# A change to a kernel

A Trainium2 kernel in Tile. Each change is traced through the code before it is run; then its result is given, and at the end why.

## The inputs

From the reference program:

~~~python
D_MODEL = 1024
BATCH = 1
SEQ = 256
DEPTH = 1
SSM_GROUP = 16
SSM_STATE = 64
SSM_WIDTH = D_MODEL // 2
SSM_GROUPS = SSM_WIDTH // SSM_GROUP
HEAD_DIM = 64
N_HEADS = D_MODEL // HEAD_DIM
N_KV = N_HEADS // 4
HPG = N_HEADS // N_KV
ATTN_WIDTH = N_HEADS * HEAD_DIM
KV_WIDTH = N_KV * HEAD_DIM
CMP_BLOCK = 32
CMP_STRIDE = 16
CMP_HIDDEN = 4 * HEAD_DIM
SLC_BLOCK = 64
SLC_TOPK = 16
WINDOW = 512
Q_CHUNK = 64
FORCED_SCORE = 1e4
IN_WIDTH = ATTN_WIDTH + 6 * KV_WIDTH + 3 * N_HEADS + SSM_WIDTH + 2 * D_MODEL
N_GROUPS = 4
EXP_PER_GROUP = 8
N_EXPERTS = N_GROUPS * EXP_PER_GROUP
TOPK_IN_GROUP = 2
D_EXPERT = D_MODEL // 4
MOE_BLOCK = 128
EPS = 1e-6
NEG = -1e30
GRID_W = 64
CTX_LEN = 256
NA_HEADS = 8
NA_WIN_R = 8
NA_WIN_C = 16
GQA_HEADS = 8
GQA_KV_HEADS = 2
Q_BLOCK = 128
ROPE_THETA = 10000.0
N_EXPERTS_2 = 32
TOP_K = 4
D_FF = D_MODEL
SWIGLU_LIMIT = 7.0
SWIGLU_ALPHA = 1.702
EXPERT_BLOCK = 128
NORM_EPS = 1e-6
NA_WIDTH = NA_HEADS * HEAD_DIM
IN_COLS = sum(IN_SPLITS)
def setup_inputs(seed=0):
    out = dict(first_inputs(seed))
    for name, value in second_inputs(seed + 1).items():
        if name != "x":
            out[name + "_2"] = value
    return out
def setup_inputs(seed=0):
    import zlib
    import numpy as np
    out = dict(_drawn_inputs(seed))
    spreads = {}
    factors = {'ada_b': 2.86,
     'norm1_g': 8.0,
     'ssm_lam_re': 8.0,
     'ssm_lam_im': 3.211,
     'ssm_log_dt': 3.302,
     'ssm_b_re': 4.525,
     'ssm_b_im': 6.224,
     'ssm_c_re': 5.281,
     'ssm_c_im': 4.282,
     'nsa_cmp_pos': 8.0,
     'norm2_g': 2.701,
     'moe_b_group': 8.0,
     'moe_b_expert': 7.041,
     'g_pre_mix_2': 2.766,
     'g_post_ffn_2': 4.008,
     'rpb_2': 4.691,
     'g_qnorm_2': 4.212,
     'g_knorm_2': 6.384,
     'b_router_2': 3.074,
     'b_gu_2': 8.0,
     'b_dn_2': 8.0}
    for name, (base, spread) in spreads.items():
        noise = np.random.default_rng([zlib.crc32(name.encode()), seed]).standard_normal(out[name].shape)
        drawn = base * np.exp(spread * noise) if base else spread * noise
        out[name] = __import__('jax').numpy.asarray(drawn.astype(out[name].dtype))
    for name, factor in factors.items():
        out[name] = (out[name] * factor).astype(out[name].dtype)
    return out
~~~

## The kernel

This version passes the check below. Parts that the changes do not touch are left out, as marked.

~~~python
import math
from collections import deque
from contextlib import ExitStack
import numpy as np
import concourse.bass as bass
import concourse.bacc as bacc
import concourse.tile as tile
from concourse import mybir
from concourse.bass import ds
from concourse.bass_utils import run_bass_kernel_spmd
F32 = mybir.dt.float32
I32 = mybir.dt.int32
# ... lines 13 to 15 left out
AX = mybir.AxisListType
PSUM = bass.MemoryType.PSUM
P = 128
D = 1024
# ... lines 20 to 70 left out
        self.tiles = {}
# ... lines 72 to 105 left out
def _body(tc, nc, a, off, es, stop, dump):
    V, S, G, PE = nc.vector, nc.scalar, nc.gpsimd, nc.tensor
    cst = es.enter_context(tc.tile_pool(name="cst", bufs=1, reuse_waits="tile"))
    psum = es.enter_context(tc.tile_pool(name="psum", bufs=1, space=PSUM))
    sm = es.enter_context(tc.tile_pool(name="sm", bufs=4, reuse_waits="tile"))
    def ps(tag, bufs, name=None):
# ... lines 112 to 216 left out
    x1 = cst.tile([P, 2, D], F32, name="x1")
# ... lines 218 to 225 left out
    pp = stp.enter_context(tc.tile_pool(name="pp", bufs=1, side="right", reuse_waits="tile"))
# ... lines 227 to 237 left out
    cx = pp.tile([P, 2, D], F32, name="cx")
# ... lines 239 to 297 left out
        pt = mmps()
# ... lines 299 to 315 left out
        S.activation(th, src, AF.Tanh, scale=0.5)
        h = sm.tile([P, 8], F32, name="hx")
        V.tensor_scalar(h, src, 0.5, None, op0=ALU.mult)
# ... lines 319 to 329 left out
    def mod_rows(key, lhs, pool=None):
        w = ring.get(key).rearrange("p (c f) -> p c f", c=8)
        pt = mmps()
# ... lines 333 to 337 left out
        S.copy(rows, pt)
        return rows
    def pick(pt, h, rows, sel=None):
# ... lines 341 to 350 left out
        pt = trps()
# ... lines 352 to 368 left out
    def expand(cols, dst, space=mmps):
        dv = dst.rearrange("q (p c) -> q c p", c=8)
        for h in range(2):
            pt = space()
            for c in range(4):
                PE.matmul(pt[:, P * c:P * c + P], bcast(cols[:, 4 * h + c:4 * h + c + 1], [P, P]), ident, start=True, stop=True)
            S.copy(dv[:, 4 * h:4 * h + 4], pt.rearrange("q (c p) -> q c p", c=4))
# ... lines 376 to 387 left out
    def rstd_from(ss, dst):
        V.tensor_tensor(ss[:, 0:1], ss[:, 0:1], ss[:, 1:2], op=ALU.add)
        V.tensor_scalar(ss[:, 0:1], ss[:, 0:1], 1.0 / D, 1e-6, op0=ALU.mult, op1=ALU.add)
        G.tensor_tensor(dst, ss[:, 0:1], mhalf, op=ALU.pow)
    def transposed(xn, dst, scale=None, shift=None):
        xv = xn.rearrange("t n (p c) -> t n c p", c=8)
        for cp in range(4):
# ... lines 395 to 398 left out
            if scale is None:
                S.copy(dst[:, 2 * cp:2 * cp + 2, :], pt.rearrange("p (c t) -> p c t", c=2))
# ... lines 401 to 411 left out
    def exact_exp(dst, src, shape, tag):
        def tl(nm, dt=F32):
            return pp.tile(shape, dt, name=f"{tag}_{nm}")
        y, kk, f, q, ki = tl("y"), tl("k"), tl("f"), tl("q"), tl("ki", I32)
# ... lines 416 to 425 left out
        V.tensor_tensor(q, q, f, op=ALU.mult)
        V.tensor_scalar(kk, kk, 127.0, None, op0=ALU.add)
        V.tensor_copy(ki, kk)
        V.tensor_scalar(ki, ki, 23, None, op0=ALU.logical_shift_left)
        V.scalar_tensor_tensor(dst, q, 1.0, ki.bitcast(F32), op0=ALU.add, op1=ALU.mult)
    def sincos(sin_dst, cos_dst, turns, tmp):
        V.tensor_scalar(tmp, turns, MAGIC, -MAGIC, op0=ALU.add, op1=ALU.add)
        V.tensor_tensor(turns, turns, tmp, op=ALU.subtract)
        tp = float(np.float32(2 * math.pi) * np.float32(1 - 2.0 ** -23))
        S.activation(sin_dst, turns, AF.Sin, scale=tp)
        V.scalar_tensor_tensor(tmp, turns, -1.0, turns, op0=ALU.mult, op1=ALU.max)
        S.activation(cos_dst, tmp, AF.Sin, scale=-tp, bias=halfpi[:tmp.shape[0]])
# ... lines 438 to 476 left out
    def scan_weights():
# ... lines 478 to 490 left out
        for j in range(2):
# ... lines 492 to 494 left out
            S.copy(BT[:, :, j, :], pt.rearrange("p (b q) -> p b q", b=4))
# ... lines 496 to 510 left out
    pt = trps()
# ... lines 512 to 514 left out
    g2 = mod_rows(("ada", 1, 0), cs, pp)
# ... lines 516 to 519 left out
    pick(pt1, 0, g2)
# ... lines 521 to 526 left out
    def proj_T(w, c0, pt, o=0, x=None, n=8):
# ... lines 528 to 530 left out
    def proj(w, c0, ncol, pt, n_t, x=None):
# ... lines 532 to 540 left out
    for b in range(4):
# ... lines 542 to 544 left out
        if b % 2 == 1:
            S.copy(uT[:, b - 1:b + 1, :], pt.rearrange("p (b t) -> p b t", b=2))
# ... lines 547 to 561 left out
        V.tensor_scalar(sq, sq, 0.044715, 1.0, op0=ALU.mult, op1=ALU.add)
        V.tensor_tensor(sq, sq, src, op=ALU.mult)
        S.activation(sq, sq, AF.Tanh, scale=math.sqrt(2.0 / math.pi))
        V.tensor_scalar(sq, sq, 0.5, 0.5, op0=ALU.mult, op1=ALU.add)
        V.tensor_tensor(dst, sq, src, op=ALU.mult)
    def scan_block(b):
        py = ps("o", 1)
# ... lines 569 to 597 left out
    def project_kv(br):
        w = wv("kv%d" % (br + 1))
        pt = mmps()
# ... lines 601 to 603 left out
        for s in range(2):
            (S.copy if s else V.tensor_copy)(kz[64 * s:64 * s + 64, br].rearrange("p (g s) t -> p s g t", g=2)[:, s],
                                             pv[64 * s:64 * s + 64])
        pt = mmps()
# ... lines 608 to 610 left out
        S.copy(vt[:, :, br, :], pt.rearrange("p (n f) -> p n f", n=2))
        ring.done()
    def project_q(gp):
        w = wv(("q", gp))
        for i2 in range(2):
# ... lines 616 to 622 left out
            S.copy(qT[:, 4 * gp + 2 * i2:4 * gp + 2 * i2 + 2, :], pt.rearrange("p (b t) -> p b t", b=2))
# ... lines 624 to 633 left out
    pt = trps()
# ... lines 635 to 646 left out
    msc = psn.tile([P, D], F32, tag="st0", name="msc")
    w = wv("kv0")
    for kv in range(2):
        pt = mmps()
# ... lines 651 to 653 left out
        for gp in range(2):
            for s in range(2):
                for r in range(2):
                    (S.copy if r else V.tensor_copy)(kx[64 * r:64 * r + 64, kv, 2 * gp + s, :], pv[64 * s:64 * s + 64, gp, r, :])
# ... lines 658 to 677 left out
    pt = trps()
# ... lines 679 to 681 left out
    S.copy(hT2[:, :, :P], pt[:, :T].rearrange("p (c q) -> p c q", c=2))
    pt = trps()
# ... lines 684 to 691 left out
    pt = trps()
# ... lines 693 to 701 left out
    pt = mmps()
# ... lines 703 to 706 left out
    V.tensor_scalar(gts, gts, 0.5, 0.5, op0=ALU.mult, op1=ALU.add)
# ... lines 708 to 719 left out
    for n in range(2):
        pt = ps("sc", 2)
# ... lines 722 to 729 left out
        V.tensor_reduce(mx, pn, axis=AX.X, op=ALU.max)
# ... lines 731 to 733 left out
        V.tensor_reduce(su, pn, axis=AX.X, op=ALU.add)
# ... lines 735 to 739 left out
    for g2 in range(2):
        pt = trps()
        for gg in range(2):
            for n in range(2):
                PE.transpose(pt[:, 256 * gg + 128 * n:256 * gg + 128 * n + 128],
                             pcm[:, n, 4 * (2 * g2 + gg):4 * (2 * g2 + gg) + 4, :].rearrange("p h n -> p (h n)"), ident)
        S.copy(pcT[:, 2 * g2:2 * g2 + 2, :], pt.rearrange("p (g t) -> p g t", g=2))
    attnT = pm.tile([P, 8, T], F32, name="attnT")
    for blk in range(8):
        gp, i = divmod(blk, 4)
        po = ps("o", 1)
        for s in range(2):
# ... lines 752 to 754 left out
            for br in range(2):
# ... lines 756 to 775 left out
                S.copy(eT, pt2[:, :384])
# ... lines 777 to 809 left out
        pt = mmps()
# ... lines 811 to 814 left out
        V.tensor_scalar(th, th, 0.5, 0.5, op0=ALU.mult, op1=ALU.add)
# ... lines 816 to 820 left out
        pt = mmps()
# ... lines 822 to 826 left out
    g1b = sta.enter_context(tc.tile_pool(name="pg1", bufs=1, reuse_waits="tile")).tile([P, D], F32, name="g1b")
# ... lines 828 to 852 left out
    nx1 = cst.tile([1, 8], I32, name="nx1")
    big1 = cst.tile([1, 1], I32, name="big1")
    def rs(shape, name, dt=F32):
        return pr.tile(shape, dt, name=name)
    def token_columns(n, xr):
        xv = x1[:, n].rearrange("t (p c) -> t c p", c=8)
        for h in range(2):
# ... lines 860 to 862 left out
            (S.copy if h else V.tensor_copy)(xr[:, 4 * h:4 * h + 4, :], pt.rearrange("p (c t) -> p c t", c=4))
    def logits(xr, wA):
        F = wA.shape[2]
        pt = mmps()
# ... lines 867 to 872 left out
        pt = trps()
# ... lines 874 to 889 left out
        pt = mmps()
# ... lines 891 to 949 left out
    def extra_blocks1():
        V.tensor_copy(cnt1, pcnt1)
        V.tensor_reduce(qm, cnt1[0:1, :].rearrange("p (q e) -> p q e", e=4), axis=AX.X, op=ALU.max)
        V.tensor_scalar(qm, qm, 1.0, -1.0, op0=ALU.max, op1=ALU.add)
        V.tensor_copy(nx1, qm)
        V.tensor_scalar(nx1, nx1, 5, None, op0=ALU.arith_shift_right)
        V.tensor_reduce(big1, nx1, axis=AX.X, op=ALU.max)
# ... lines 957 to 964 left out
    acc = p1.tile([P, 2, D], F32, name="acc")
    g2b = p1.tile([P, D], F32, name="g2b")
    pw1 = w1s.enter_context(tc.tile_pool(name="pw1", bufs=1, reuse_waits="tile"))
# ... lines 968 to 978 left out
    def gather1(q, slots, tag, sT=None, between=None):
# ... lines 980 to 1005 left out
        pt = trps()
# ... lines 1007 to 1010 left out
        S.copy(sT, pt[:, :T].rearrange("p (c s) -> p c s", c=2))
# ... lines 1012 to 1027 left out
    def turn1(act, aT):
        pt = trps()
# ... lines 1030 to 1032 left out
        S.copy(aT, pt[:, :T].rearrange("p (c s) -> p c s", c=2))
    def down1(q, aT, sT, first, tag, each=None):
        pds = []
        for h in range(2):
            pd = mmps() if not tag else trps() if h else xps()
            pds.append(pd)
            for c in range(2):
                for j in range(4):
                    w = ring.get(("dn1", 4 * q + j // 2 * 2)).rearrange("p (j c f) -> p j c f", j=2, c=2)
                    PE.matmul(pd[32 * j:32 * j + 32, :], aT[:, c, 32 * j:32 * j + 32], w[:, j % 2, c, 512 * h:512 * h + 512],
# ... lines 1043 to 1067 left out
    def head_norm(pv, nh, grow, dst, pool, tag, scale=1.0):
# ... lines 1069 to 1071 left out
        V.tensor_reduce(ss, sq, axis=AX.X, op=ALU.add)
# ... lines 1073 to 1077 left out
    def ctx0():
        w = wv(("ctx", 0))
        for b2 in range(2):
# ... lines 1081 to 1083 left out
            S.copy(kac[:, 2 * b2:2 * b2 + 2, :], pt.rearrange("p (b t) -> p b t", b=2))
        ring.done()
    def ctx1():
        w = wv(("ctx", 1))
        for n in range(2):
            pt = mmps()
            proj(w, 0, 512, pt, n, x=hcT)
            S.copy(vac[:, n], pt)
        ring.done()
    def ctx2():
        w = ring.get(("ctx", 2))[:, :2048].rearrange("p (c f) -> p c f", c=8)
        for n in range(2):
            pt = mmps()
            proj(w, 0, 256, pt, n, x=hcT)
            S.copy(vbc[:, n], pt[:, P:T])
# ... lines 1099 to 1102 left out
            S.copy(kbc[:, P * n:P * n + P], pt[:, :P])
        ring.done()
    def beyond1():
        more = nc.values_load(big1, min_val=0, max_val=7, skip_runtime_bounds_check_because="at most 256 tokens")
        with tc.If(more > 1):
            with tc.tile_pool(name="pf1", bufs=1, side="right", reuse_waits="tile") as pf:
# ... lines 1109 to 1111 left out
                for n in range(2):
                    hTf = pw1.tile([P, 8, P], F32, tag="xTx", name="hTf")
                    all_tokens(pf.tile([P, 2 * D], F32, tag="wg", name="xnf")[:, :D], rstd2, A2, sh2[:, :, 0], n, hTf)
                    with tc.For_i(0, 32, 1) as e:
                        for f in range(2):
                            wg = pf.tile([P, 8, 2, P], F32, tag="wg", name="wg")
                            wd = pf.tile([P, D], F32, tag="wd", name="wd")
# ... lines 1119 to 1130 left out
                            S.copy(avT, pt[:, :P])
                            for h in range(2):
                                pd = mmps()
                                PE.matmul(pd, avT, wd[:, 512 * h:512 * h + 512], start=True, stop=True)
                                o = acc[:, n, 512 * h:512 * h + 512]
                                gd = pf.tile([P, 512], F32, tag="fgd", name="fgd")
                                V.tensor_tensor(gd, pd, g2b[:, 512 * h:512 * h + 512], op=ALU.mult)
# ... lines 1138 to 1147 left out
    for q in range(8):
        if q == 2:
# ... lines 1150 to 1152 left out
            pcx = cxo.enter_context(tc.tile_pool(name="pcx", bufs=1, side="right", reuse_waits="tile"))
            kac = pcx.tile([P, 4, T], F32, tag="kac", name="kac")
            vac = pcx.tile([P, 2, 512], F32, tag="vac", name="vac")
            kvbc = pcx.tile([P, 2, T], F32, tag="kvbc", name="kvbc")
# ... lines 1157 to 1162 left out
        if q == 5:
            fgb = phc.tile([P, 2, D], F32, tag="hc", name="fgb")[:, 0]
# ... lines 1165 to 1167 left out
        sTx = pw1.tile([P, 2, P], F32, tag="sTx", name="sTx")
        nv = nc.values_load(nx1[0:1, q:q + 1], min_val=0, max_val=7, skip_runtime_bounds_check_because="at most 256 tokens")
        def extras():
            with tc.If(nv > 0):
                turn1(act1(up1(q, gather1(q, iota[:, 32:64], "x", sTx)[0], "x"), "x"), aTx)
        if q > 0:
            extras()
        act = act1(up1(q, xT, "", True) if q else pg[0], "")
        if q == 0:
            extras()
# ... lines 1178 to 1180 left out
        aT = pw1.tile([P, 2, P], F32, tag="aT", name="aT")
        turn1(act, aT)
        if q < 7:
            down1(q, aT, sT, q == 0, "")
        with tc.If(nv > 0):
            down1(q, aTx, sTx, False, "x")
        if q == 7:
            down1(q, aT, sT, False, "", finish_half)
# ... lines 1189 to 1196 left out
    for n in range(2):
        V.tensor_tensor(ssq[:, n, 0:1], ssq[:, n, 0:1], ssq[:, n, 1:2], op=ALU.add)
        V.tensor_scalar(rr[:, n, 0:1], ssq[:, n, 0:1], 1.0 / D, 1e-6, op0=ALU.mult, op1=ALU.add)
        V.tensor_scalar(rr[:, n, 1:2], ssq[:, n, 2:3], ssq[:, n, 3:4], 1.0 / D, op0=ALU.add, op1=ALU.mult)
# ... lines 1201 to 1238 left out
    for b2 in range(2):
        pt = mmps()
        for b in range(2):
            proj_T(w, 128 * (2 * b2 + b), pt, 256 * b, x=hT)
        S.copy(kaT[:, 2 * b2:2 * b2 + 2, :], pt.rearrange("p (b t) -> p b t", b=2))
# ... lines 1244 to 1248 left out
        pt = mmps()
# ... lines 1250 to 1257 left out
    for n in range(2):
        pt = mmps()
        proj(w, 0, 512, pt, n, x=hT)
        S.copy(va[:, n], pt)
# ... lines 1262 to 1281 left out
    for n in range(2):
        pt = mmps()
        proj(w, 0, 256, pt, n, x=hT)
        S.copy(vb[:, n], pt[:, P:T])
# ... lines 1286 to 1294 left out
        pt = mmps()
        proj(w, 0, 512, pt, n, x=hT)
# ... lines 1297 to 1303 left out
    def heads_to_columns():
        for n in range(2):
            pt = trps()
            PE.transpose(pt[:, :P], krs[n].rearrange("p h d -> p (h d)"), ident)
            for s in range(2):
                S.copy(kbz[64 * s:64 * s + 64, s, P * n:P * n + P], pt[64 * s:64 * s + 64, :P])
        for n in range(2):
# ... lines 1311 to 1313 left out
            S.copy(qbT[:, :, P * n:P * n + P], pt.rearrange("p (i t) -> p i t", i=4))
# ... lines 1315 to 1317 left out
    def finish(e, su, n, vals, out, s):
        V.reciprocal(su, su)
        V.tensor_scalar(e, e, su, None, op0=ALU.mult)
# ... lines 1321 to 1324 left out
        S.copy(eT, pt2)
        for j in range(4):
            PE.matmul(out, vals[j], eT[:, P * j:P * j + P], start=(j == 0), stop=(j == 3), tile_position=(0, 64 * s))
    def att_a(b):
        po = ps("o", 1)
        for s in range(2):
            h = 2 * b + s
            for n in range(2):
# ... lines 1333 to 1341 left out
                V.tensor_reduce(mx[:, 1:2], pt[:, T:], axis=AX.X, op=ALU.max)
# ... lines 1343 to 1348 left out
                vals = [(va if j < 2 else vac)[:, j % 2, 64 * h:64 * h + 64] for j in range(4)]
                finish(e, su[:, 0:1], n, vals, po[64 * s:64 * s + 64, P * n:P * n + P], s)
        V.tensor_copy(oaT[:, b, :].rearrange("p (n t) -> p n t", n=2), backwards(po[:, :T].rearrange("p (n t) -> p n t", n=2)))
    def att_b(b):
        po = ps("o", 1)
        for s in range(2):
            h = 2 * b + s
            g, i = divmod(h, 4)
            for n in range(2):
# ... lines 1358 to 1363 left out
                V.tensor_reduce(mx[:, 0:1], pt, axis=AX.X, op=ALU.max)
# ... lines 1365 to 1382 left out
    gtb = pk.tile([P, D], F32, name="gtb")
# ... lines 1384 to 1414 left out
    y = pk.tile([P, 2, D], F32, name="y2")
# ... lines 1416 to 1421 left out
    xrs = [pcx.tile([P, 8, P], F32, tag=("kac", "vac")[n], name="xr2") for n in range(2)]
    w = wv(("wo2", 0))
    w_ = wv(("wo2", 1))
    def mixed2(n, j, between=None):
        pt = mmps()
        for c in range(8):
            PE.matmul(pt, sg[:, c, 128 * n:128 * n + 128], (w, w_)[j][:, c, :], start=(c == 0), stop=(c == 7))
            if c == 4 and between is not None:
                between()
        V.tensor_tensor(y[:, n, 512 * j:512 * j + 512], pt, gtb[:, 512 * j:512 * j + 512], op=ALU.mult)
        S.activation(ps("o", 1), pt, AF.Square, accum_out=ssy[:, n, j:j + 1])
    def added2(n):
        rstd_from(ssy[:, n], ry[:, n:n + 1])
        for h in range(2):
            o = slice(512 * h, 512 * h + 512)
            V.scalar_tensor_tensor(x1[:, n, o], y[:, n, o], ry[:, n:n + 1], x1[:, n, o], op0=ALU.mult, op1=ALU.add)
            square_half(ss4, n, h)
    mixed2(0, 0)
    mixed2(1, 0)
    ring.done()
    mixed2(0, 1)
    added2(0)
    mixed2(1, 1, lambda: token_columns(0, xrs[0]))
    ring.done()
    lt = logits(xrs[0], wA2)
    rstd_from(ss4[:, 0], r4[:, 0:1])
    added2(1)
    token_columns(1, xrs[1])
    rstd_from(ss4[:, 1], r4[:, 1:2])
    b2s.close()
    if stop == "x3":
        nc.sync.dma_start(dump["x1"], x1)
        return
    ringx = es.enter_context(tc.tile_pool(name="ringx", bufs=NR3, reuse_waits="tile"))
    ring.add(ringx, NR3)
    p2 = es.enter_context(tc.tile_pool(name="p2", bufs=1, reuse_waits="tile"))
    acc = phc.tile([P, 2, D], F32, tag="hc", name="acc2")
    W2 = p2.tile([P, 2, 32], F32, name="W2")
    posm2 = p2.tile([P, 2, 32], F32, name="posm2")
    cnt2 = p2.tile([P, 32], F32, name="cnt2")
    nx2 = p2.tile([1, 32], I32, name="nx2")
    bgu = pcx.tile([P, 512], F32, tag="kvbc", name="bgu")
    bdn = p2.tile([64, 512], F32, name="bdn")
    G.dma_start(bgu, a["b_gu_2"][0].rearrange("e (q f) -> (e q) f", q=4))
    G.dma_start(bdn, a["b_dn_2"][0].rearrange("e (q f) -> (e q) f", q=2))
    r2 = es.enter_context(ExitStack())
    pr = r2.enter_context(tc.tile_pool(name="pr2", bufs=1, side="right", reuse_waits="tile"))
    lg2 = pr.tile([P, 2, 32], F32, name="lg2")
    M2 = pr.tile([P, 2, 32], F32, name="M2")
    t8s = []
    ohs = sm.tile([P, 512], F32, tag="modrows", bufs=1, name="oh4")[:, :256].rearrange("p (n k e) -> p n k e", n=2, k=4)
    for n in range(2):
        t8 = pr.tile([P, 8], F32, tag="u8", bufs=2, name="u8")
        i8 = pr.tile([P, 8], U32, tag="j8", bufs=2, name="j8")
        f8 = pr.tile([P, 8], F32, tag="f8", bufs=2, name="f8_")
        oh = ohs[:, n]
        if n:
            lt = logits(xrs[1], wA2)
        V.scalar_tensor_tensor(lg2[:, n], lt, r4[:, n:n + 1], cb2, op0=ALU.mult, op1=ALU.add)
        V.max(t8, lg2[:, n])
        V.max_index(i8, t8, lg2[:, n])
        V.tensor_copy(f8, i8)
        V.tensor_tensor(oh, bcast(iota[:, None, 0:32], [P, 4, 32]), bcast(f8[:, 0:4, None], [P, 4, 32]), op=ALU.is_equal)
        V.tensor_reduce(M2[:, n], oh.rearrange("p k e -> p e k"), axis=AX.X, op=ALU.add)
        t8s.append(t8)
    pcnt2 = slots_of(M2, posm2)
    def weights2():
        for n in range(2):
            t8, oh = t8s[n], ohs[:, n]
            sc = pr.tile([P, 8], F32, tag="sc8", bufs=2, name="sc8")
            V.tensor_scalar(sc[:, 5:6], t8[:, 0:1], -1.0, None, op0=ALU.mult)
            S.activation(sc[:, 0:4], t8[:, 0:4], AF.Exp, bias=sc[:, 5:6], accum_out=sc[:, 4:5])
            V.reciprocal(sc[:, 4:5], sc[:, 4:5])
            V.tensor_scalar(sc[:, 0:4], sc[:, 0:4], sc[:, 4:5], None, op0=ALU.mult)
            V.tensor_tensor(oh, oh, bcast(sc[:, 0:4, None], [P, 4, 32]), op=ALU.mult)
            V.tensor_reduce(W2[:, n], oh.rearrange("p k e -> p e k"), axis=AX.X, op=ALU.add)
    def extra_blocks2():
        V.tensor_copy(cnt2, pcnt2)
        qm2 = pr.tile([1, 32], F32, name="qm2")
        V.tensor_scalar(qm2, cnt2[0:1, :], 1.0, -1.0, op0=ALU.max, op1=ALU.add)
# ... lines 1502 to 1508 stand in the diff
        for nm, t in (("W2", W2), ("cnt2", cnt2), ("nx2", nx2)):
            nc.sync.dma_start(dump[nm], t)
        return
    w2s = es.enter_context(ExitStack())
    pw2 = w2s.enter_context(tc.tile_pool(name="pw2", bufs=1, reuse_waits="tile"))
    xv = x1.rearrange("t n (p c) -> t n c p", c=8)
    G.memset(acc, 0.0)
    def gather2(e, ne, slots, tag, sT=None, between=None):
        m = slots.shape[1]
        w = m * ne
        Sm = pw2.tile([P, 2, ne, m], F32, tag="Sm2" + tag, name="Sm2")
        Sw = pw2.tile([P, 2, ne, m], F32, tag="Sw2" + tag, name="Sw2")
        es_ = slice(e, e + ne)
        for n in range(2):
            V.tensor_tensor(Sw[:, n], bcast(posm2[:, n, es_, None], [P, ne, m]), bcast(slots[:, None, :], [P, ne, m]), op=ALU.is_equal)
            V.tensor_scalar(Sm[:, n], Sw[:, n], r4[:, n:n + 1], None, op0=ALU.mult)
            if between is None:
                V.tensor_tensor(Sw[:, n], Sw[:, n], bcast(W2[:, n, es_, None], [P, ne, m]), op=ALU.mult)
        xT = pw2.tile([P, 8, w], F32, tag="xT2" + tag, name="xT2")
        per = min(8, 512 // w)
        for c0 in range(0, 8, per):
            pt = xps() if tag else ps("sc", 2)
            for c in range(per):
                for n in range(2):
                    PE.matmul(pt[:, w * c:w * c + w], xv[:, n, c0 + c, :], Sm[:, n].rearrange("p e s -> p (e s)"), start=(n == 0), stop=(n == 1))
            for c in range(per):
                cc = c0 + c
                if c0:
                    S.activation(xT[:, cc], pt[:, w * c:w * c + w], AF.Identity, scale=A4[:, cc:cc + 1], bias=sh4[:, cc])
                else:
                    V.tensor_scalar(xT[:, cc], pt[:, w * c:w * c + w], A4[:, cc:cc + 1], sh4[:, cc], op0=ALU.mult, op1=ALU.add)
        if between is not None:
            between(xT)
            for n in range(2):
                V.tensor_tensor(Sw[:, n], Sw[:, n], bcast(W2[:, n, es_, None], [P, ne, m]), op=ALU.mult)
        pt = trps()
        for n in range(2):
            PE.transpose(pt[:w, P * n:P * n + P], Sw[:, n].rearrange("p e s -> p (e s)"), ident)
        if sT is None:
            sT = pw2.tile([w, 2, P], F32, tag="sT2", bufs=2, name="sT2")
        S.copy(sT, pt[:w, :T].rearrange("p (n t) -> p n t", n=2))
        return xT, sT
    def up2(e, xT):
        pg = [mmps(), mmps()]
        first = -1 if e else 0
        for c in list(range(first, 8)) + [-1] * (e == 0):
            w = None if c < 0 else ring.get(("gu", e, c // 2)).rearrange("p (c f) -> p c f", c=2)[:, c % 2]
            for i in range(2):
                for j in range(2):
                    r, o = 4 * e + 2 * i + j, 1024 * i + 512 * j
                    PE.matmul(pg[i][64 * j:64 * j + 64, :], bcast(ident[:, r:r + 1], [P, 64]) if c < 0 else xT[:, c, :],
                              bgu if c < 0 else w[:, o:o + 512], start=(c == first), stop=(c == (7 if e else -1)), tile_position=(0, 64 * j))
            if e and c % 2 and c > 0:
                ring.done()
        return pg
    def act2(pg, l=None):
        n = pg[0].shape[1]
        g = pw2.tile([P, 512], F32, tag="g2", name="g2")[:, :n]
        V.tensor_scalar(g, pg[0], 7.0, None, op0=ALU.min)
        sgm = pw2.tile([P, 512], F32, tag="s2", name="s2")[:, :n]
        S.activation(sgm, g, AF.Sigmoid, scale=1.702)
        if l is None:
            l = pw2.tile([P, 512], F32, tag="l2", name="l2")
        V.tensor_scalar(l, pg[1], 7.0, -7.0, op0=ALU.min, op1=ALU.max)
# ... lines 1573 to 1585 stand in the diff
            r = 2 * e + j
            PE.matmul(pd[64 * j:64 * j + 64, :], bcast(ident[:64, r:r + 1], [64, 64]), bdn, start=True, stop=False, tile_position=(0, 64 * j))
        return pd
    def down2(e, pd, aT, y):
        for f in range(8):
            w = ring.get(("dn", e, f // 4)).rearrange("p (c f) -> p c f", c=4)[:, f % 4]
            for j in range(2):
                PE.matmul(pd[64 * j:64 * j + 64, :], aT[:, f % 4, f // 4, :], w[:, 512 * j:512 * j + 512], start=False, stop=(f == 7),
                          tile_position=(0, 64 * j))
            if f % 4 == 3:
                ring.done()
        for j in range(2):
            S.copy(y[:, 512 * j:512 * j + 512], pd[64 * j:64 * j + 64, :])
    def scatter2(y, sT):
        for n in range(2):
            for h in range(2):
                pc = ps("sc", 2)
                PE.matmul(pc, sT[:, n, :], y[:, 512 * h:512 * h + 512], start=True, stop=True)
                o = acc[:, n, 512 * h:512 * h + 512]
                V.tensor_tensor(o, o, pc, op=ALU.add)
    def extra_up(e, b, l, sT):
        xT, _ = gather2(e, 1, iota[:, 32 * b:32 * b + 32], "x", sT)
        pt = mmps()
        for c in range(8):
            w = ring.get(("gu", e, c // 2)).rearrange("p (c i f) -> p c i f", c=2, i=2)[:, c % 2]
            for j in range(4):
                PE.matmul(pt[32 * j:32 * j + 32].rearrange("p (i f) -> p i f", i=2), xT[:, c, :], w[:, :, 256 * j:256 * j + 256],
                          start=(c == 0), stop=False, tile_position=(0, 32 * j))
        for j in range(4):
            for i in range(2):
                r = 4 * e + 2 * i + j // 2
                PE.matmul(pt[32 * j:32 * j + 32, 256 * i:256 * i + 256], bcast(ident[:, r:r + 1], [P, 32]),
                          bgu[:, 256 * (j % 2):256 * (j % 2) + 256], start=False, stop=(i == 1), tile_position=(0, 32 * j))
        pg = [pt[:, 256 * i:256 * i + 256] for i in range(2)]
        act2(pg, l)
    def extra_down(e, l, sT):
        pt = trps()
        for i in range(2):
            PE.transpose(pt[:, P * i:P * i + P], l[:, P * i:P * i + P], ident)
        aT = pw2.tile([P, 2, 4, 32], F32, tag="xT2x", name="aTx2")
        S.copy(aT, pt[:, :T].rearrange("p (i j s) -> p i j s", i=2, j=4))
        pd = xps()
        for f in range(-1, 8):
            w = None if f < 0 else ring.get(("dn", e, f // 4)).rearrange("p (c f) -> p c f", c=4)[:, f % 4]
            for q in range(4):
                out = pd[32 * q:32 * q + 32, 0:256]
                if f < 0:
                    r = 2 * e + q // 2
                    PE.matmul(out, bcast(ident[:64, r:r + 1], [64, 32]), bdn[:, 256 * (q % 2):256 * (q % 2) + 256],
                              start=True, stop=False, tile_position=(0, 32 * q))
                else:
                    PE.matmul(out, aT[:, f % 2, f // 2, :], w[:, 256 * q:256 * q + 256], start=False, stop=(f == 7),
                              tile_position=(0, 32 * q))
        y = pcx.tile([P, D], F32, tag="vac", name="yx2")[:32]
        for q in range(4):
            (S.copy if q % 2 else V.tensor_copy)(y[:, 256 * q:256 * q + 256], pd[32 * q:32 * q + 32, 0:256])
        scatter2(y, sT)
    first64 = iota[:, 0:64]
    def beyond2():
        more = nc.values_load(big2, min_val=0, max_val=7, skip_runtime_bounds_check_because="at most 256 tokens")
        with tc.If(more > 3):
            big, small = ring.spare("big"), ring.spare("small")
            hTf = big[:, :8 * T].rearrange("p (c t) -> p c t", c=8)
            wgf = big[:, 8 * T:]
            wg = wgf.rearrange("p (c j f) -> p c j f", c=8, j=2)
            cuts = np.cumsum([0, D, D, T, P, P, P, P, 64, 64])
            wd, bd_, bg, g, sgm, l, lT, wov, wtm = [small[:, i:j] for i, j in zip(cuts[:-1], cuts[1:])]
            wov, wtm = [t.rearrange("p (n e) -> p n e", n=2) for t in (wov, wtm)]
            bd_, bg = bd_[0:1], bg[0:1]
            for n in range(2):
                all_tokens(wgf[:, :D], r4, A4, sh4[:, :, 0], n, hTf[:, :, P * n:P * n + P])
            V.scalar_tensor_tensor(wov, posm2, 128.0, W2, op0=ALU.is_ge, op1=ALU.mult)
            with tc.For_i(0, 32, 1) as e:
                nc.sync.dma_start(bd_, a["b_dn_2"][0][ds(e, 1), :])
                def add_out(lhs, rhs, n, h):
                    pd = mmps()
                    PE.matmul(pd, lhs, rhs, start=True, stop=True)
                    o = acc[:, n, 512 * h:512 * h + 512]
                    V.scalar_tensor_tensor(o, pd, wov[:, n, 0:1], o, op0=ALU.mult, op1=ALU.add)
                for n in range(2):
                    for h in range(2):
                        add_out(k("ones")[0:1, :], bd_[:, 512 * h:512 * h + 512], n, h)
                for f in range(8):
                    for j in range(2):
                        o = D * j + P * f
                        nc.sync.dma_start(wg[:, :, j], wgu[ds(e, 1), :, o:o + P].rearrange("o (p c) f -> p (o c) f", p=P))
                        nc.sync.dma_start(bg[:, P * j:P * j + P], a["b_gu_2"][0][ds(e, 1), o:o + P])
                    nc.sync.dma_start(wd, wdn[ds(e, 1), P * f:P * f + P, :].rearrange("o p f -> (o p) f"))
                    for n in range(2):
                        pg = mmps()
                        PE.matmul(pg[:, :T], k("ones")[0:1, :], bg, start=True, stop=False)
                        for c in range(8):
                            PE.matmul(pg[:, :T], hTf[:, c, P * n:P * n + P], wg[:, c].rearrange("p j f -> p (j f)"), start=False, stop=(c == 7))
                        V.tensor_scalar(g, pg[:, :P], 7.0, None, op0=ALU.min)
                        S.activation(sgm, g, AF.Sigmoid, scale=1.702)
                        V.tensor_scalar(l, pg[:, P:T], 7.0, -7.0, op0=ALU.min, op1=ALU.max)
                        V.scalar_tensor_tensor(l, l, 1.0, g, op0=ALU.add, op1=ALU.mult)
                        V.tensor_tensor(l, l, sgm, op=ALU.mult)
                        pt = trps()
                        PE.transpose(pt[:, :P], l, ident)
                        S.copy(lT, pt[:, :P])
                        for h in range(2):
                            add_out(lT, wd[:, 512 * h:512 * h + 512], n, h)
                V.tensor_copy(wtm[:, :, 0:31], wov[:, :, 1:32])
                V.tensor_copy(wov[:, :, 0:31], wtm[:, :, 0:31])
    pg = []
    def first2(xT):
        pg.extend(up2(0, xT[:, :, 0:64]))
        weights2()
        extra_blocks2()
    cur = gather2(0, 2, first64, "", between=first2)
# ... lines 1697 to 1705 stand in the diff
                extra_up(e, 2, lx[0], sTx[0])
                with tc.If(nv > 2):
                    extra_up(e, 3, lx[1], sTx[1])
        def rest():
            with tc.If(nv > 1):
                extra_down(e, lx[0], sTx[0])
                with tc.If(nv > 2):
                    extra_down(e, lx[1], sTx[1])
        return extras, rest
    for e in range(30):
        odd = e % 2
# ... lines 1717 to 1723 stand in the diff
        if e == 0:
            extras()
            ring.done(4)
        if odd:
            cur = gather2(e + 1, 2, first64, "")
        if old is not None:
            scatter2(*old)
# ... lines 1731 to 1755 stand in the diff
        for h in range(2):
            pc = ps("sc", 2) if n == 0 else trps() if h else xps()
# ... lines 1758 to 1764 stand in the diff
        o = slice(512 * h, 512 * h + 512)
        PE.matmul(pc, sT[:, n, :], y[:, o], start=False, stop=True)
        S.activation(fin2[:, 3 * D:3 * D + 512], pc, AF.Square, accum_out=ssa[:, n, h:h + 1])
        V.tensor_tensor(z2[:, n, o], pc, gt2b[:, o], op=ALU.mult)
        if h:
            rstd_from(ssa[:, n], ra[:, n:n + 1])
    for n in range(2):
        for h in range(2):
            o = slice(512 * h, 512 * h + 512)
            V.scalar_tensor_tensor(acc[:, n, o], z2[:, n, o], ra[:, n:n + 1], x1[:, n, o], op0=ALU.mult, op1=ALU.add)
            (nc.scalar if h else nc.sync).dma_start(a["out"][0, P * n:P * n + P, o], acc[:, n, o])
_INS = [
    "x", "c", "ada_w", "ada_b", "norm1_g", "w_in", "ssm_lam_re", "ssm_lam_im", "ssm_log_dt", "ssm_b_re", "ssm_b_im",
    "ssm_c_re", "ssm_c_im", "ssm_d", "ssm_w_glu", "ssm_w_o", "nsa_cmp_pos", "nsa_cmp_w1", "nsa_cmp_w2", "nsa_w_o",
    "w_out", "norm2_g", "moe_w_group", "moe_b_group", "moe_w_expert", "moe_b_expert", "moe_w_gate", "moe_w_up",
    "moe_w_down", "final_g", "c_2", "ctx_2", "c_ctx_2", "w_mod_2", "b_mod_2", "g_pre_mix_2", "g_post_mix_2",
    "g_pre_ffn_2", "g_post_ffn_2", "w_in_2", "rpb_2", "g_qnorm_2", "g_knorm_2", "w_out_a_2", "w_out_b_2", "w_o_2",
    "w_router_2", "b_router_2", "w_gu_2", "b_gu_2", "w_dn_2", "b_dn_2",
]
def kernel(**inputs):
    nc = bacc.Bacc("TRN2", target_bir_lowering=False, num_devices=1)
    consts, off = shape_constants()
    arrays = {f"in_{n}": np.ascontiguousarray(inputs[n]) for n in _INS}
    arrays["in_consts"] = consts
    aps = {n[3:]: nc.dram_tensor(n, v.shape, mybir.dt.from_np(v.dtype), kind="ExternalInput").ap() for n, v in arrays.items()}
    aps["out"] = nc.dram_tensor("out", (1, T, D), F32, kind="ExternalOutput").ap()
    with tile.TileContext(nc) as tc:
        body(tc, aps, off)
    r = run_bass_kernel_spmd(nc, [arrays], core_ids=[0])
    return r.results[0]["out"]
~~~

## The check

Each version is built for the chip and then run in the instruction-level simulator with its race detector on. The run must end, and the outputs must be finite and agree with the reference within bounds. A version can fail by a data race, a semaphore race, a deadlock, NaN or inf, wrong values, a read of memory that it has not written, or a refusal by the build. The simulator fills memory that was never written with NaN and refuses most reads of bytes that still belong to an earlier tile. Tile gives a tile its slot at its first write; tiles of one tag take their slots in the order in which the code first writes them, while other ready work may be reordered; a deadlock over slots is found when the kernel is built.

## Change 1, to the kernel above

~~~diff
--- before.py
+++ after.py
@@ -1502,7 +1502,9 @@
         V.tensor_copy(nx2, qm2)
         V.tensor_scalar(nx2, nx2, 5, None, op0=ALU.arith_shift_right)
         V.tensor_reduce(big2, nx2, axis=AX.X, op=ALU.max)
+        V.tensor_reduce(last2, nx2[:, 30:32], axis=AX.X, op=ALU.max)
     big2 = p2.tile([1, 1], I32, name="big2")
+    last2 = p2.tile([1, 1], I32, name="last2")
     if stop == "r2":
         weights2()
         extra_blocks2()
@@ -1573,13 +1575,12 @@
         V.scalar_tensor_tensor(l, l, 1.0, g, op0=ALU.add, op1=ALU.mult)
         V.tensor_tensor(l, l, sgm, op=ALU.mult)
         return l
-    def turn2(pool, tag, l):
+    def turn2(l, aT):
         pt = trps()
         for i in range(4):
             PE.transpose(pt[:, P * i:P * i + P], l[:, P * i:P * i + P], ident)
-        aT = pool.tile([P, 4, 2, 64], F32, tag=tag, name="aT2")
-        S.copy(aT, pt.rearrange("p (i j s) -> p i j s", i=4, j=2))
-        return aT
+        S.copy(aT, pt)
+        return aT.rearrange("p (i j s) -> p i j s", i=4, j=2)
     def bias2(e):
         pd = mmps()
         for j in range(2):
@@ -1697,9 +1698,11 @@
     ordered.close()
     r2.close()
     old = None
-    def overflow(e):
-        sTx = [pw2.tile([32, 2, P], F32, tag=f"sTx{b}", name="sTx2") for b in range(2)]
-        lx = [pw2.tile([P, 256], F32, tag=f"lx{b}", name="lx2") for b in range(2)]
+    def overflow_space():
+        return ([pw2.tile([32, 2, P], F32, tag=f"sTx{b}", name="sTx2") for b in range(2)],
+                [pw2.tile([P, 256], F32, tag=f"lx{b}", name="lx2") for b in range(2)])
+    def overflow(e, space):
+        sTx, lx = space
         nv = nc.values_load(nx2[0:1, e:e + 1], min_val=0, max_val=7, skip_runtime_bounds_check_because="at most 256 tokens")
         def extras():
             with tc.If(nv > 1):
@@ -1717,7 +1720,7 @@
         xT, sT = cur
         if not odd:
             y = pcx.tile([P, D], F32, tag="kac", name="yy2")
-        extras, rest = overflow(e)
+        extras, rest = overflow(e, overflow_space())
         if e:
             extras()
         l = act2(up2(e, xT[:, :, 64 * odd:64 * odd + 64]) if e else pg)
@@ -1731,25 +1734,30 @@
             old = None
         rest()
         pd = bias2(e)
-        down2(e, pd, turn2(pw2, "g2", l), y[64 * odd:64 * odd + 64])
+        down2(e, pd, turn2(l, pw2.tile([P, 512], F32, tag="g2", name="aT2")), y[64 * odd:64 * odd + 64])
         if odd:
             old = (y, sT)
     xT, sT = cur
     y = pcx.tile([P, D], F32, tag="kac", name="yy2")
-    extras, rest = overflow(30)
+    space = overflow_space()
+    extras, rest = overflow(30, space)
     extras()
     l = act2(up2(30, xT[:, :, 0:64]))
     scatter2(*old)
-    aT = turn2(pcx, "vac", l)
+    aT = turn2(l, pcx.tile([P, D], F32, tag="vac", name="aT2")[:, :512])
     fin2 = ring.spare("fin2")
     gt2b, z2 = fin2[:, :D], fin2[:, D:3 * D].rearrange("p (n d) -> p n d", n=2)
     expand(gc[:, 3, :, 0], gt2b, trps)
     l = act2(up2(31, xT[:, :, 64:128]))
-    down2(30, bias2(30), aT, y[0:64])
-    rest()
-    extras, rest = overflow(31)
-    extras()
-    rest()
+    pd = bias2(30)
+    aT31 = turn2(l, fin2[:, 3 * D + 512:])
+    down2(30, pd, aT, y[0:64])
+    rare = nc.values_load(last2, min_val=0, max_val=7, skip_runtime_bounds_check_because="at most 256 tokens")
+    with tc.If(rare > 1):
+        rest()
+        extras, rest = overflow(31, space)
+        extras()
+        rest()
     beyond2()
     sums = []
     for n in range(2):
@@ -1758,7 +1766,7 @@
             PE.matmul(pc, ident, acc[:, n, 512 * h:512 * h + 512], start=True, stop=False)
             sums.append((n, h, pc))
     pd = bias2(31)
-    down2(31, pd, turn2(pw2, "g2", l), y[64:128])
+    down2(31, pd, aT31, y[64:128])
     ssa = pw2.tile([P, 2, 2], F32, name="ssa")
     ra = pw2.tile([P, 2], F32, name="ra")
     for n, h, pc in sums:
~~~

### Trace

1. The hunks in order.
 - `extra_blocks2` gains a reduce of `nx2[:, 30:32]` into `last2`, a new [1,1] int32 tile of pool `p2`.
 - `turn2` takes its destination, copies flat, and returns a rearranged view.
 - `overflow` is split: `overflow_space()` makes the tiles of tags `sTx0/1` and `lx0/1`, and `overflow(e, space)` uses them.
 - The loop passes a fresh space per `e`, and a `g2` tile [P,512] to `turn2`.
 - In the tail, experts 30 and 31 share one space; `aT` is the first 512 columns of a `vac` tile; `aT31` is `fin2[:, 3584:]`, written before `down2(30, ...)`.
 - `rest()` of 30 and all overflow work of 31 move into `tc.If(rare > 1)`, with `rare` loaded from `last2`.
 - `down2(31, ...)` reads `aT31` instead of a late `g2` tile.

2. `last2`. The writer is `V.tensor_reduce(last2, nx2[:, 30:32], axis=AX.X, op=ALU.max)`. Input is [1,2], output [1,1], both int32 in SBUF, and the line above has the same form with `big2`. It reads `nx2` after the shift on the same engine; the Trainium skill warns that a Vector read-after-write without a semaphore can be stale, but both are tile accesses whose order Tile tracks. Is the name bound in time? `extra_blocks2` runs from `first2` inside `gather2(0, 2, ...)`, or in the `r2` stop branch, and `last2 = p2.tile(...)` stands before both. The read is `nc.values_load(last2, ...)` in the tail, long after. The growth is one small padded tile.

3. Can the guard skip needed work? `nx2` is (max(count,1) - 1) >> 5. Count 64 gives 1, count 65 gives 2, count 256 gives 7, so the declared range 0 to 7 holds. `rest()` of 30 acts only when `nx2[30] > 1`. Since `rare` is the larger of `nx2[30]` and `nx2[31]`, either value above 1 makes `rare > 1`.
   - Counts 70 and 10 give values 2 and 0, `rare` 2: the block runs, `rest` of 30 works, both parts of 31 skip.
   - Counts 10 and 70 give 0 and 2: `rest` of 30 skips, 31 runs.
   - Counts 64 and 64 give 1 and 1: no work is due for either. The inner tests remain in place, so the guard only adds a cheap exit.

4. The shared space. Expert 30: `extras()` may write `lx[0]` and `sTx[0]` by `extra_up(30, 2, lx[0], sTx[0])`, and the second pair under `nv > 2`. Inside the guard, `rest()` reads them under the same two tests of the same `nv`, then `extras()` of 31 writes them, and the last `rest()` reads them. Can 31 overwrite before 30 is read? Program order on the same tiles is read, then write, and Tile orders that WAR. Can 31's `rest` read unwritten bytes? Its tests use 31's own `nv`, the one its `extras` used. The closures hold: the first `rest` is called before `extras, rest = overflow(31, space)` rebinds the name, and `sTx, lx = space` are the same tiles. Before, a second tile of a one-slot tag waited for the release of the first; now no release is needed.

5. A register loaded inside an `If`: `overflow(31, space)` issues `values_load` within `tc.If(rare > 1)`. Every use of the value lies in the same block, so an untaken branch leaves no later reader with an unset register. `nv` of 30 and `rare` are loaded outside, ahead of their uses. Nesting reaches three conditionals against two in the loop. No printed line limits that, though `values_load` inside an `If` has no other printed example; this is a residual risk.

6. `turn2`. `S.copy(aT, pt)` moves [P,512] fp32 from PSUM to SBUF. The former destination was a [P,4,2,64] tile written through "p (i j s)" with i=4, j=2, so s=64 and the flat order is identical. `down2` indexes `aT[:, f % 4, f // 4, :]`: for f=0 columns 0 to 63, for f=5 i=1, j=1, columns 192 to 255, for f=7 i=3, j=1, columns 448 to 511. All match. In the loop the `g2` tile is first written by the copy, after `act2` has read its own `g`, so its slot order is g, aT2, g again as before. The tile() call made before `trps()` takes nothing by itself.

7. `vac` for expert 30: the tile is [P,D] and only 512 columns are used, and `vac` already holds [P,D] as `yx2`. Could `yx2` in `rest()` collide with `aT`? `down2(30, pd, aT, ...)` stands before the guard, so the last reader of `aT` precedes the first write of `yx2`, in an order that slot release can satisfy. In `extras()` of 30, no `vac` tile is written. That one closes.

8. `aT31 = turn2(l, fin2[:, 3 * D + 512:])`. The copy needs exactly 512 columns, hence a 4096-wide `fin2`. `ring.spare` is left out. Other ring slots are 4096 wide: `up2` views "gu" as c=2 and reaches column 2048 of each half; `big` in `beyond2` is 2048 plus 8*2*128 = 4096. A width of 4096 for `fin2` is consistent, giving columns 3584 to 4095. The other users are `gt2b` 0 to 1023, `z2` 1024 to 3071 and the Square output 3072 to 3583, so nothing overlaps.

9. Does anything overwrite `aT31` during the guard or `beyond2`? `gt2b` lies in the same `fin2`, is written before both and read after both in `z2`'s multiply. So the spare pieces `big` and `small` must already be apart from `fin2` on the passing path, and the added columns belong to that slot. That a spare slot's final columns are free rests on the unseen `ring.spare`; nothing printed contradicts it.

10. PSUM and slots in the tail. `up2(31)` takes two mm tiles, `act2` drains them, and `bias2(30)` takes one. `turn2` takes a trps tile, released by its copy, before `down2` drains `pd`. The mm bank held by `pd` is not needed by `turn2`. Then `rest()` uses trps, xps and sc tiles, and `extras()` uses mm, by which point `pd` is drained by the two `S.copy(y...)`. The `sums` tiles of sc, xps and trps open after `beyond2()`; the former late `turn2` asked for a trps bank while one was held by `sums`, and that request is gone. No cycle forms.

11. Values and ring order. `l` of expert 31 in tag `l2` is written after `turn2` of 30 has transposed the earlier `l`, and read before the guard; `extras()` of 31 writes `lx`, not `l2`. Ring calls keep their relative order: up2(31), dn 30, extra parts, dn 31. `scatter2` in the guard adds into `acc` before `beyond2()` and before the identity matmuls read `acc`. `y[0:64]` and `y[64:128]` are both written before the closing matmul over `y`.

12. Weighing. No fault was found. The riskiest new access is the write and late read of `fin2[:, 3584:4096]`; it closes on the 4096-wide ring slots and on `accum_out` scratch ending at `3 * D + 512`. Lesser doubts are the unseen `ring.spare` and the register load within the conditional. The forecast is that the version runs to the end and agrees with the reference.

Verdict before the run: it passes the check (chance of passing: 84 in 100).

### Result

The version passed the check.

## Why change 1 passed

A near version deadlocked:

~~~text
DeadlockException: Deadlock detected!
Tile sTx2_20295 (needed by I-20306, BassTileConditionalBlock from kernel.py::1706) is waiting for a slot of tag 'sTx0' of pool 'pw2' (bufs=1); all of that tag's slots are held by sTx2_19824.
If the tiles on a line above must be live at the same time, raise bufs= for their tag or give some of them another tag.
  line 1796, in kernel: with tile.TileContext(nc) as tc:
~~~

From that version to this one:

~~~diff
--- before.py
+++ after.py
@@ -1699,7 +1699,9 @@
     r2.close()
     old = None
-    def overflow(e):
-        sTx = [pw2.tile([32, 2, P], F32, tag=f"sTx{b}", name="sTx2") for b in range(2)]
-        lx = [pw2.tile([P, 256], F32, tag=f"lx{b}", name="lx2") for b in range(2)]
+    def overflow_space():
+        return ([pw2.tile([32, 2, P], F32, tag=f"sTx{b}", name="sTx2") for b in range(2)],
+                [pw2.tile([P, 256], F32, tag=f"lx{b}", name="lx2") for b in range(2)])
+    def overflow(e, space):
+        sTx, lx = space
         nv = nc.values_load(nx2[0:1, e:e + 1], min_val=0, max_val=7, skip_runtime_bounds_check_because="at most 256 tokens")
         def extras():
@@ -1719,5 +1721,5 @@
         if not odd:
             y = pcx.tile([P, D], F32, tag="kac", name="yy2")
-        extras, rest = overflow(e)
+        extras, rest = overflow(e, overflow_space())
         if e:
             extras()
@@ -1738,5 +1740,6 @@
     xT, sT = cur
     y = pcx.tile([P, D], F32, tag="kac", name="yy2")
-    extras, rest = overflow(30)
+    space = overflow_space()
+    extras, rest = overflow(30, space)
     extras()
     l = act2(up2(30, xT[:, :, 0:64]))
@@ -1753,5 +1756,5 @@
     with tc.If(rare > 1):
         rest()
-        extras, rest = overflow(31)
+        extras, rest = overflow(31, space)
         extras()
         rest()
~~~

The easiest place to break was the one-slot tags `sTx0`, `sTx1`, `lx0` and `lx1` of `pw2` around `with tc.If(rare > 1):`. Expert 30's `extras()` stands before that block and its `rest()` inside, so its tiles live across the boundary. `overflow_space()` is called once for the tail, and both `overflow(30, space)` and `overflow(31, space)` take its tiles. Expert 31 rewrites the same tiles, which needs only read-then-write order, and no slot of these tags has to change hands inside the block.

The near version called `overflow(31)` inside the block, which made new tiles. The message says `sTx2_20295`, needed by conditional block I-20306, waits for tag `sTx0` (bufs=1), held by `sTx2_19824`. Likely these are expert 31's and expert 30's tiles. The wait and the holder come from the message. Tile's rule is that an `If` is scheduled as a discrete unit; that the old tile's release therefore falls outside the block, behind the very work that waits, is likely, not printed.

Tiles used only inside fare differently: `yx2` of tag `vac` is made there for both experts, and this version builds. In the kernel before the change, `overflow(31)` also made new tiles, but `rest()` and the calls stood outside any enclosing `If`, so the release could come between.

On a chip. No chip run of this version is shown, and a pass in the simulator leaves that open.

The trace in hindsight. The forecast was right. Step 4 decided it: with shared tiles "now no release is needed". It did not say why a release inside the guard would fail, and step 12 ranked `fin2[:, 3584:4096]` as the riskiest access instead of the slot tags. Steps 8 and 9 rested on the left-out `ring.spare`, and step 10's bank count on left-out pool helpers. The pass settles, for the simulator, the width of those `fin2` columns, their freedom on the branches that ran, the slots of the tail's PSUM tiles and the acceptance of a `values_load` inside the `If`. Whether the checked inputs ever took the `rare > 1` branch, or the `more > 3` branch of `beyond2`, is not printed.

To carry over. When work moves into an enclosing `tc.If`, check each one-slot tag for a tile first written before the block and last read inside it; a new tile of that tag inside the block can wait for a release that the block itself holds back, while reusing the same tile needs none.
